# A change to a kernel

A Trainium2 kernel in Tile for eight cores. Each change is traced through the code before it is run; then its result is given, and at the end why.

## The inputs

From the reference program:

~~~python
D_MODEL = 2048
BATCH = 1
SEQ = 512
DEPTH = 1
CHUNK = 64
Q_BLOCK = 2 * CHUNK
MIX_WIDTH = D_MODEL
ATTN_WIDTH = MIX_WIDTH // 2
ATTN_HEADS = 8
ATTN_HEAD_DIM = ATTN_WIDTH // ATTN_HEADS
LRU_WIDTH = MIX_WIDTH - ATTN_WIDTH
LRU_BLOCKS = 8
LRU_BLOCK_DIM = LRU_WIDTH // LRU_BLOCKS
CONV_WIDTH = 4
LRU_C = 8.0
OFF_Q = 0
OFF_K = OFF_Q + ATTN_WIDTH
OFF_V = OFF_K + ATTN_WIDTH
OFF_F = OFF_V + ATTN_WIDTH
OFF_LX = OFF_F + ATTN_HEADS
OFF_LY = OFF_LX + LRU_WIDTH
IN_COLS = OFF_LY + LRU_WIDTH
PEER_HEADS = 8
PEER_N_KEYS = 128
PEER_N_EXPERTS = PEER_N_KEYS * PEER_N_KEYS
PEER_QUERY_DIM = 256
PEER_HALF = PEER_QUERY_DIM // 2
PEER_TOPK = 16
PEER_TOKEN_BLOCK = 128
N_ADA = 6
EPS = 1e-6
kernel_name = 'hymba_fox_rglru_peer_adaln'
_drawn_inputs = setup_float32
def setup_float32(seed: int = 0) -> dict:
    key = jax.random.key(0)
    ks = jax.random.split(key, 26)
    f32 = jnp.float32
    L, D = DEPTH, D_MODEL
    def nrm(k, shape, scale):
        return jax.random.normal(k, shape, f32) * scale
    a0 = jax.random.uniform(ks[12], (L, LRU_WIDTH), f32, 0.9, 0.999) ** (1.0 / LRU_C)
    return {
        'x': nrm(ks[0], (BATCH, SEQ, D), 1.0),
        'c': nrm(ks[1], (BATCH, D), 1.0),
        'w_ada': nrm(ks[2], (L, D, N_ADA * D), 0.5 * D ** -0.5),
        'b_ada': nrm(ks[3], (L, N_ADA * D), 0.01),
        'g_mix': 1.0 + nrm(ks[4], (L, D), 0.05),
        'w_in': nrm(ks[5], (L, D, IN_COLS), D ** -0.5),
        'b_f': jax.random.uniform(ks[6], (L, ATTN_HEADS), f32, 1.0, 4.0),
        'conv_w': nrm(ks[7], (L, CONV_WIDTH, LRU_WIDTH), CONV_WIDTH ** -0.5),
        'conv_b': nrm(ks[8], (L, LRU_WIDTH), 0.01),
        'lru_w_a': nrm(ks[9], (L, LRU_BLOCKS, LRU_BLOCK_DIM, LRU_BLOCK_DIM), LRU_BLOCK_DIM ** -0.5),
        'lru_b_a': nrm(ks[10], (L, LRU_WIDTH), 0.01),
        'lru_w_x': nrm(ks[11], (L, LRU_BLOCKS, LRU_BLOCK_DIM, LRU_BLOCK_DIM), LRU_BLOCK_DIM ** -0.5),
        'lru_b_x': nrm(ks[13], (L, LRU_WIDTH), 0.01),
        'lru_lambda': jnp.log(a0) - jnp.log1p(-a0),
        'g_attn_out': 1.0 + nrm(ks[14], (L, ATTN_WIDTH), 0.05),
        'g_lru_out': 1.0 + nrm(ks[15], (L, LRU_WIDTH), 0.05),
        'w_out': nrm(ks[16], (L, MIX_WIDTH, D), MIX_WIDTH ** -0.5),
        'g_ffn': 1.0 + nrm(ks[17], (L, D), 0.05),
        'peer_w_q': nrm(ks[18], (L, D, PEER_HEADS * PEER_QUERY_DIM), D ** -0.5),
        'peer_k1': nrm(ks[19], (L, PEER_HEADS, PEER_N_KEYS, PEER_HALF), PEER_HALF ** -0.5),
        'peer_k2': nrm(ks[20], (L, PEER_HEADS, PEER_N_KEYS, PEER_HALF), PEER_HALF ** -0.5),
        'peer_u': nrm(ks[21], (L, PEER_N_EXPERTS, D), D ** -0.5),
        'peer_v': nrm(ks[22], (L, PEER_N_EXPERTS, D), 1.0),
        'g_final': 1.0 + nrm(ks[23], (D,), 0.05),
    }
def setup_float32(seed=0):
    import zlib
    import numpy as np
    out = dict(_drawn_inputs(seed))
    spreads = {}
    factors = {'conv_b': 3.893,
     'lru_b_a': 39.652,
     'lru_b_x': 8.0,
     'g_attn_out': 2.847,
     'g_lru_out': 2.672}
    for name, (base, spread) in spreads.items():
        noise = np.random.default_rng([zlib.crc32(name.encode()), seed]).standard_normal(out[name].shape)
        drawn = base * np.exp(spread * noise) if base else spread * noise
        out[name] = __import__('jax').numpy.asarray(drawn.astype(out[name].dtype))
    for name, factor in factors.items():
        out[name] = (out[name] * factor).astype(out[name].dtype)
    return out
def setup_inputs():
    return {k: jnp.asarray(v).astype(jnp.bfloat16) for k, v in setup_float32(0).items()}
~~~

## The kernel

This version passes the check below. Parts that the changes do not touch are left out, as marked.

~~~python
import numpy as np
import concourse.bass as bass
import concourse.tile as tile
from concourse import mybir
F32 = mybir.dt.float32
BF = mybir.dt.bfloat16
U32 = mybir.dt.uint32
ALU = mybir.AluOpType
ACT = mybir.ActivationFunctionType
AX = mybir.AxisListType
GROUPS = [list(range(8))]
A8 = ("core_a", "core_b", "hbm")
EPS = 1e-6
NEG = -1.0e30
def input_shard_spec():
    return {
        "conv_w": (None, None, A8),
        "conv_b": (None, A8),
        "lru_w_a": (None, A8, None, None),
        "lru_b_a": (None, A8),
        "lru_w_x": (None, A8, None, None),
        "lru_b_x": (None, A8),
# ... lines 23 to 32 left out
def _consts():
    p = np.arange(128)
    ident = np.eye(128, dtype=np.float32)
    ones = np.ones((128, 128), np.float32)
    mask = np.where(p[None, :] <= p[:, None], 0.0, NEG).astype(np.float32)
    bs = (p[:, None] % 32 == p[None, :] % 32).astype(np.float32)
    return np.concatenate([ident, ones, mask, bs], 1)
def _consts_bf():
    import ml_dtypes
    p = np.arange(128)
    ident = np.eye(128)
    iota = np.tile(p[None, :], (128, 1)).astype(np.float64)
    m = np.arange(32)
    sela = (p[:, None] % 16 == m[None, :]).astype(np.float64)
    ones = np.ones((128, 32))
    tri = p[:, None] <= p[None, :]
    return np.concatenate([ident, iota, sela, ones, tri, np.ones((128, 128))], 1).astype(ml_dtypes.bfloat16)
def _band():
    import ml_dtypes
    x = np.arange(960)
    return (x[:, None] - 448 == np.arange(64)[None, :]).astype(ml_dtypes.bfloat16)
def kernel(tc, ins, outs):
    nc = tc.nc
    x, c, w_ada, b_ada = ins["x"], ins["c"], ins["w_ada"], ins["b_ada"]
    out = outs[0]
    V, S, G, P = nc.vector, nc.scalar, nc.gpsimd, nc.tensor
# ... lines 59 to 63 left out
    with ExitStack() as es:
# ... lines 65 to 72 left out
        def bank(shape=(128, 512), dt=F32):
            t = ps.tile(list(shape), dt, tag="b", name="pb")
            return t
        def blkt(shape, dt=BF):
            return blk.tile(shape, dt, tag="blk", name="blk")
        cf = cp.tile([128, 512], F32, name="cf")
        cb = cp.tile([128, 576], BF, name="cb")
        c_r = cp.tile([16, 128], BF, name="c_r")
# ... lines 81 to 83 left out
        maskf, bsf = cf[:, 256:384], cf[:, 384:512]
        identb, iotab, sela = cb[:, 0:128], cb[:, 128:256], cb[:, 256:288]
        onesb, trib, allb = cb[:, 288:320], cb[:, 320:448], cb[:, 448:576]
        wada_v = w_ada[0, :, :].rearrange("(k p) (j d) -> p k j d", p=128, j=6)
        def load_ada(j):
            t0 = blkt([128, 8, 256])
            t1 = blkt([128, 8, 256])
            for h, t in ((0, t0), (1, t1)):
                nc.sync.dma_start(out=t[:], in_=wada_v[:, 8 * h:8 * h + 8, j, bass.ds(pid * 256, 256)])
            return t0, t1
        def load_x(i):
            t = blkt([128, 2048])
            nc.sync.dma_start(out=t[:], in_=x[0, 128 * i:128 * i + 128, :])
            xt.append(t)
# ... lines 98 to 102 left out
        brow = cp.tile([1, 6, 256], BF, name="brow")
        nc.sync.dma_start(
            out=brow[:],
            in_=b_ada[0:1, :].rearrange("o (j d) -> o j d", j=6)[:, :, bass.ds(pid * 256, 256)])
        gmixr = cp.tile([1, 256], BF, name="gmixr")
# ... lines 108 to 111 left out
        win = big.tile([128, 16, 641], BF, name="win", tag="S1")
        w_in = ins["w_in"][0, :, :].rearrange("(k p) n -> p k n", p=128)
        def load_win(o, d, n):
            nc.sync.dma_start(out=win[:, :, d:d + n], in_=w_in[:, :, bass.ds(pid * n + o, n)])
        load_win(3080, 256, 128)
        def colload(name, src, n=1):
            t = cp.tile([128, n], BF, name=name + "_b")
            with nc.allow_non_contiguous_dma("small"):
                nc.sync.dma_start(out=t[:], in_=src)
            f = cp.tile([128, n], F32, name=name)
            G.tensor_copy(f[:], t[:])
            return f
        def vec(n):
            return ins[n][0, :].rearrange("(p o) -> p o", o=1)
        lam = colload("lam", vec("lru_lambda"))
        cw = colload("cw", ins["conv_w"][0, :, :].rearrange("i c -> c i"), 4)
# ... lines 128 to 130 left out
        lwa = cp.tile([128, 128], BF, name="lwa")
        nc.sync.dma_start(out=lwa[:], in_=ins["lru_w_a"][0, 0, :, :])
        lwx = cp.tile([128, 128], BF, name="lwx")
# ... lines 134 to 138 left out
        bf8 = cp.tile([1, 1], BF, name="bf8")
        nc.sync.dma_start(out=bf8[:], in_=ins["b_f"][0:1, bass.ds(pid, 1)])
        bf8f = cp.tile([1, 1], F32, name="bf8f")
        G.tensor_copy(bf8f[:], bf8[:])
        load_win(0, 0, 128)
        load_win(1024, 128, 128)
        gat = colload("gat", vec("g_attn_out"))
        glr = colload("glr", vec("g_lru_out"))
        R = big.tile([128, 6, 2048], BF, name="R")
        uT = {}
        PEU = (0, 5, 13, 14, 15)
        def load_u(e):
            if e >= 16:
                return
            src = ins["peer_u"][0, 128 * e:128 * e + 128, :]
            if e in PEU:
                nc.sync.dma_start(out=R[:, e % 4, :], in_=src)
                return
            for a in range(4):
                nc.sync.dma_start(out=R[32 * a:32 * a + 32, e % 4, :].rearrange("p (g f) -> p g f", g=4),
                                  in_=src[:, 512 * a:512 * a + 512].rearrange("(g i) f -> i g f", g=4))
        def transpose_u(e, engines="AA"):
            ur = R[:, e % 4, :]
            ut = blkt([128, 16, 128])
            uT[e] = ut
            if e in PEU:
                S.copy(ut[:].rearrange("p m (r j) -> p m r j", r=8), ur.rearrange("p (r m j) -> p m r j", r=8, m=16))
                for h in range(2):
                    pb = bank([128, 1024], BF)
                    for k in range(8):
                        P.transpose(pb[:, 128 * k:128 * k + 128], ut[:, 8 * h + k, :], identb)
                    (V.tensor_copy if engines[h] == "V" else S.copy)(ut[:, 8 * h:8 * h + 8, :].rearrange("p k e -> p (k e)"), pb[:])
                load_u(e + 4)
        fills = [(e, g) for e in range(16) if e not in PEU for g in range(4)]
        def fill(n):
            for _ in range(n):
                e, g = fills.pop(0)
                if g == 0:
                    transpose_u(e)
                V.transpose(uT[e][:, :, 32 * g:32 * g + 32],
                            R[:, e % 4, 512 * g:512 * g + 512].rearrange("p (r m j) -> p m r j", r=2, m=16))
                if g == 3:
                    load_u(e + 4)
        gffnr = cp.tile([1, 256], BF, name="gffnr")
        nc.sync.dma_start(out=gffnr[:], in_=ins["g_ffn"][0:1, bass.ds(pid * 256, 256)])
        for j in (2, 4, 3, 5):
            ada[j] = load_ada(j)
        wo = [blkt([128, 8, 256]) for _ in range(2)]
        for h in range(2):
            nc.sync.dma_start(out=wo[h][:], in_=ins["w_out"][0, :, :].rearrange("(k p) n -> p k n", p=128)[:, 8 * h:8 * h + 8, :])
        for e in range(4):
            load_u(e)
        xs = big.tile([128, 4, 256], BF, name="xs")
# ... lines 192 to 196 left out
        kks = cp.tile([128, 2, 128], BF, name="kks")
        nc.sync.dma_start(out=kks[:, 0, :], in_=ins["peer_k1"][0, 0, :, :])
        nc.sync.dma_start(out=kks[:, 1, :], in_=ins["peer_k2"][0, 0, :, :])
        selt = cp.tile([128, 4, 64], BF, name="selt")
        nc.sync.dma_start(out=selt[:], in_=band_d[bass.ds(448 - pid * 64, 512), :].rearrange("(i p) t -> p i t", p=128))
        gfr = cp.tile([128, 512], BF, name="gfr")
        for q in range(4):
            nc.sync.dma_start(out=gfr[32 * q:32 * q + 32, :], in_=ins["g_final"][512 * q:512 * q + 512].rearrange("(o f) -> o f", o=1).to_broadcast([32, 512]))
        ms = tc.manual_schedule(engines={mybir.EngineType.PE, mybir.EngineType.Activation, mybir.EngineType.DVE})
        ms.__enter__()
        eps_c = cp.tile([128, 1], F32, name="eps_c")
        V.memset(eps_c[:], EPS)
        def rsqrt_mean(dst, src, n):
            S.activation(dst, src, ACT.Ln, scale=1.0 / n, bias=eps_c[:])
            S.activation(dst, dst, ACT.Exp, scale=-0.5)
        def hilo(src, w, name):
            t = wk.tile([128, 2, w], BF, name=name)
            V.tensor_copy(t[:, 0, :], src)
            V.tensor_sub(t[:, 1, :], src, t[:, 0, :])
            return t
        def spread(out, hl, i, rhs, start=True, stop=True):
            for b in range(2):
                P.matmul(out, lhsT=hl[:, b, i:i + 1].to_broadcast([128, 128]), rhs=rhs,
                         start=start and b == 0, stop=stop and b == 1)
        def allgather(dst, src, pat="R p f -> S p R f"):
            with tc.collective(replica_groups=GROUPS, shared_outs=[dst], sems=1) as cc:
                (rc,) = cc.sems
                inc = cc.remote_dma_broadcast_einops(dst, src, remote_sem=rc, repeat=pat)
                cc.wait_inc(rc, inc, acquire=[dst])
        def alltoall(dst, src, pat):
            with tc.collective(replica_groups=GROUPS, shared_outs=[dst], sems=1) as cc:
                (rc,) = cc.sems
                inc = cc.remote_dma_broadcast_einops(dst, src, remote_sem=rc, rearrange=pat)
                cc.wait_inc(rc, inc, acquire=[dst])
        pc0 = bank([128, 16], BF)
        P.transpose(pc0[:], c_r[:], identb[0:16, 0:16])
        scf = cp.tile([128, 16], F32, name="scf")
        sct = cp.tile([128, 16], F32, name="sct")
        scb = cp.tile([128, 16], BF, name="scb")
        V.tensor_copy(scf[:], pc0[:])
        S.activation(sct[:], scf[:], ACT.Tanh, scale=0.5)
        V.tensor_scalar(sct[:], sct[:], 1.0, 0.5, ALU.add, ALU.mult)
        V.tensor_mul(scb[:], sct[:], scf[:])
        S.preload_act_table_set("natural_log_exp_and_others")
        def mod_mm(j):
            pm = bank([1, 256])
            for k in range(16):
                P.matmul(pm[:], lhsT=scb[:, k:k + 1], rhs=ada[j][k // 8][:, k % 8, :], start=(k == 0), stop=(k == 15))
            return pm
        def mod_scale(dst, pm, j, g):
            r = wk.tile([1, 256], F32, name="modrow")
            V.tensor_tensor(r[:], pm[:], brow[:, j, :], ALU.add)
            V.scalar_tensor_tensor(dst, r[:], 1.0, g, ALU.add, ALU.mult)
        def to_cols(g, j, name):
            pb = bank([128, 2, 8])
            for h in range(2):
                P.matmul(pb[:, h, :], lhsT=g[:, 256 * j + 128 * h:256 * j + 128 * h + 128], rhs=identf[0:8, 0:8],
                         start=True, stop=True)
            t = cp.tile([128, 16], F32, name=name)
            V.tensor_copy(t[:].rearrange("p (r h) -> p h r", h=2), pb[:])
            return t
        m1 = cp.tile([1, 512], F32, name="m1")
        mod_scale(m1[:, 0:256], mod_mm(1), 1, gmixr[:])
        pm0 = mod_mm(0)
        V.tensor_tensor(m1[:, 256:512], pm0[:], brow[:, 0, :], ALU.add)
        g1 = cp.tile([8, 512], F32, name="g1")
        allgather(g1[:], m1[:], "R p f -> S (R p) f")
        ssx = cp.tile([128, 4], F32, name="ssx")
        rsx = cp.tile([128, 4], F32, name="rsx")
        htt = big.tile([128, 16, 512], BF, name="htt", tag="S2")
        ht = [htt[:, k, :] for k in range(16)]
        def x_stat(i):
            junk = big.tile([128, 2048], BF, name="junk", tag="S3")
            r = rsx[:, i:i + 1]
            S.activation(junk[:], xt[i][:], ACT.Square, accum_out=ssx[:, i:i + 1])
            rsqrt_mean(r, ssx[:, i:i + 1], 2048)
            V.tensor_scalar(xt[i][:], xt[i][:], r, None, ALU.mult)
        def x_tr(i, engines):
            for h in range(2):
                pb = bank([128, 8, 128], BF)
                for k in range(8):
                    P.transpose(pb[:, k, :], xt[i][:, 1024 * h + 128 * k:1024 * h + 128 * k + 128], identb)
                (V.tensor_copy if engines[h] == "V" else S.copy)(htt[:, 8 * h:8 * h + 8, 128 * i:128 * i + 128], pb[:])
        x_stat(0)
        x_stat(1)
# ... lines 282 to 294 left out
        sp = cp.tile([128, 4], F32, name="sp")
# ... lines 296 to 302 left out
        hb = cp.tile([128, 2], F32, name="hb")
        V.tensor_scalar(hb[:, 0:1], lba[:], 0.5, None, ALU.mult)
        V.tensor_scalar(hb[:, 1:2], lbx[:], 0.5, None, ALU.mult)
        def proj(d):
            pb = bank()
            for k in range(16):
                P.matmul(pb[:], lhsT=win[:, k, d:d + 128], rhs=ht[k], start=(k == 0), stop=(k == 15))
            return pb
        def ftile(name):
            return tf.tile([128, 512], F32, name=name, tag="f")
        def htile(name):
            return th.tile([128, 512], BF, name=name, tag="h")
        msg = big.tile([128, 2, 520], BF, name="msg")
# ... lines 316 to 344 left out
        bfc = cp.tile([128, 1], F32, name="bfc")
        V.tensor_copy(bfc[:], bfb[:])
        vn = th.tile([128, 4, 128], BF, name="vn", tag="h")
        fc = wk.tile([128, 4], F32, name="fc", bufs=1)
        for i in range(4):
            pb = bank([128, 129])
            for k in range(16):
                P.matmul(pb[:], lhsT=htt[:, k, 128 * i:128 * i + 128], rhs=win[:, k, 512:641], start=(k == 0), stop=(k == 15))
            S.copy(vn[:, i, :], pb[:, 0:128])
            V.tensor_scalar(fc[:, i:i + 1], pb[:, 128:129], bfc[:], None, ALU.add)
        fa = wk.tile([128, 4], F32, name="fa", bufs=1)
        S.activation(fa[:], fc[:], ACT.Abs)
        S.activation(fa[:], fa[:], ACT.Exp, scale=-1.0)
        S.activation(fa[:], fa[:], ACT.Ln, bias=1.0)
        fm = wk.tile([128, 4], F32, name="fm", bufs=1)
        V.tensor_scalar(fm[:], fc[:], 0.0, None, ALU.min)
        nlf = wk.tile([128, 4], F32, name="nlf", bufs=1)
        V.tensor_sub(nlf[:], fa[:], fm[:])
        nls = wk.tile([128, 3], F32, name="nls", bufs=1)
# ... lines 364 to 367 left out
        nsh = hilo(nls[:], 3, "nsh")
        V.scalar_tensor_tensor(tz[:], tz[:], 0.5, thi[:], ALU.mult, ALU.mult)
        hh = ftile("hh")
        V.tensor_tensor_scan(hh[:], aa[:], tz[:], 0.0, ALU.mult, ALU.add)
        V.tensor_mul(hh[:], hh[:], gl[:])
        sql = htile("sql")
        V.tensor_scalar(msg[:, :, 256:512], hh[:].rearrange("p (u t) -> p u t", u=2), glr[:], None, ALU.mult)
        qT, kT = htile("qT"), htile("kT")
        pq = proj(0)
# ... lines 377 to 383 left out
        pk = proj(128)
        S.copy(kT[:], pk[:])
        ncum, ncd = ftile("ncum"), ftile("ncd")
        S.copy(ncum[:], pcum[:])
        for i in range(4):
            V.tensor_add(ncd[:, 128 * i:128 * i + 128], pcum[:, 128 * i:128 * i + 128], maskf)
        PT = [htile(f"PT{j}") for j in range(4)]
# ... lines 391 to 397 left out
        def softmax_a(i):
            n = 128 * (i + 1)
            pb = pl[i]
            lg = ftile("lg")
            if i:
                V.tensor_add(lg[:, 0:n - 128], pb[:, 0:n - 128], ncum[:, 0:n - 128])
            V.tensor_add(lg[:, n - 128:n], pb[:, n - 128:n], ncd[:, n - 128:n])
            mx = wk.tile([128, 4], F32, name="mx", bufs=4)
            V.reduce_max(mx[:, 0:1], lg[:, 0:n], axis=AX.X)
            V.tensor_scalar(mx[:, 1:2], mx[:, 0:1], -1.0, None, ALU.mult)
            pr = ftile("pr")
            S.activation(pr[:, 0:n], lg[:, 0:n], ACT.Exp, bias=mx[:, 1:2], accum_out=mx[:, 2:3])
            return pr, mx
        def softmax_b(i, pr, mx):
            n = 128 * (i + 1)
            V.reciprocal(mx[:, 3:4], mx[:, 2:3])
            p = htile("prb")
            V.tensor_scalar(p[:, 0:n], pr[:, 0:n], mx[:, 3:4], None, ALU.mult)
            pt = bank([128, 512], BF)
            for j in range(i + 1):
                P.transpose(pt[:, 128 * j:128 * j + 128], p[:, 128 * j:128 * j + 128], identb)
            for j in range(i + 1):
                S.copy(PT[j][:, 128 * i:128 * i + 128], pt[:, 128 * j:128 * j + 128])
        mga = cp.tile([1, 768], F32, name="mga")
        mrg = big.tile([128, 2, 8, 520], BF, name="mrg", tag="S3")
        def merge(u):
            po = bank([128, 256])
            for i in (2 * u, 2 * u + 1):
                for j in range(i + 1):
                    P.matmul(po[:, 128 * (i % 2):128 * (i % 2) + 128], lhsT=vn[:, j, :], rhs=PT[j][:, 128 * i:128 * i + 128],
                             start=(j == 0), stop=(j == i))
            V.tensor_scalar(msg[:, u, 0:256], po[:], gat[:], None, ALU.mult)
            sqa = th.tile([128, 256], BF, name="sqa", tag="h")
            S.activation(sqa[:], po[:], ACT.Square)
            pst = bank([128, 4])
            for i in range(2):
                P.matmul(pst[:, 2 + i:3 + i], lhsT=sql[:, 256 * u + 128 * i:256 * u + 128 * i + 128], rhs=onesb[:, 0:1], start=True, stop=True)
            for i in range(2):
                P.matmul(pst[:, i:i + 1], lhsT=sqa[:, 128 * i:128 * i + 128], rhs=onesb[:, 0:1], start=True, stop=True)
            V.tensor_copy(msg[:, u, 512:516], pst[:])
            V.tensor_sub(msg[:, u, 516:520], pst[:], msg[:, u, 512:516])
            allgather(mrg[:, u], msg[:, u])
        m2 = cp.tile([1, 256], F32, name="m2")
        gcol = cp.tile([128, 6], F32, name="gcol")
        s0 = softmax_a(0)
        s1 = softmax_a(1)
        pm2 = mod_mm(2)
        softmax_b(0, *s0)
        softmax_b(1, *s1)
        merge(0)
        s2 = softmax_a(2)
        s3 = softmax_a(3)
        transpose_u(0, "VA")
        pm4 = mod_mm(4)
        softmax_b(2, *s2)
        V.tensor_tensor(mga[:, 0:256], pm2[:], brow[:, 2, :], ALU.add)
        softmax_b(3, *s3)
        mod_scale(mga[:, 256:512], pm4, 4, gffnr[:])
        merge(1)
        xsT = big.tile([128, 2, 512], BF, name="xsT")
        for h in range(2):
            pb = bank([128, 512], BF)
            for i in range(4):
                P.transpose(pb[:, 128 * i:128 * i + 128], xs[:, i, 128 * h:128 * h + 128], identb)
            S.copy(xsT[:, h, :], pb[:])
        es2.close()
        wk = es.enter_context(tc.sbuf_pool(name="wk2", bufs=2, reuse_waits="tile"))
        mid = big.tile([128, 10, 512], F32, name="mid", tag="S1")
        msg2 = big.tile([128, 2, 2, 258], BF, name="msg2")
        mst = wk.tile([128, 2, 4], BF, name="mst", bufs=1)
        zst = wk.tile([128, 2, 8, 4], BF, name="zst", bufs=1)
        x1n = big.tile([128, 4, 256], BF, name="x1n")
        sqx = wk.tile([128, 2, 512], BF, name="sqx", bufs=1)
        zr = big.tile([128, 2, 16, 258], BF, name="zr", tag="S2")
        g2 = cp.tile([8, 256], F32, name="g2")
        def halves(ap):
            return ap.rearrange("p (a t) -> p a t", a=2)
        def wout_stats(u):
            st = wk.tile([128, 4], F32, name="st")
            V.tensor_reduce(st[:], mrg[:, u, :, 512:520].rearrange("p r (t s) -> p s r t", t=2), axis=AX.XY, op=ALU.add)
            rsm = wk.tile([128, 4], F32, name="rsm")
            rsqrt_mean(rsm[:], st[:], 1024)
            return hilo(rsm[:], 4, "rsh")
        def wout_mm(u, h):
            pp = bank([128, 2, 256])
            for a in range(2):
                for r in range(8):
                    P.matmul(pp[:, a, :], lhsT=wo[a][:, r, 128 * h:128 * h + 128], rhs=mrg[:, u, r, 256 * a:256 * a + 256],
                             start=(r == 0), stop=(r == 7))
            return pp
        def wout_scale(u, rsh):
            pb = bank([128, 4, 128])
            for i in range(4):
                spread(pb[:, i, :], rsh, i, identb)
            S.copy(mid[:, 2 + u, :], pb[:].rearrange("p a t -> p (a t)"))
        def wout_post(u, h, pp):
            rsb = halves(mid[:, 2 + u, :])
            x1T = halves(mid[:, u, :])
            t = halves(mid[:, 4 + h, :])
            V.scalar_tensor_tensor(t, pp[:], gcol[:, h:h + 1], rsb, ALU.mult, ALU.mult)
            V.tensor_add(t[:, 0, :], t[:, 0, :], xsT[:, h, 256 * u:256 * u + 256])
            V.tensor_add(x1T[:, h, :], t[:, 0, :], t[:, 1, :])
            S.activation(sqx[:, h, 256 * u:256 * u + 256], x1T[:, h, :], ACT.Square)
            V.tensor_scalar(msg2[:, u, h, 0:256], x1T[:, h, :], gcol[:, 2 + h:3 + h], None, ALU.mult)
        def wout_sums(u):
            ps2 = bank([128, 2])
            for i in range(2):
                for h in range(2):
                    P.matmul(ps2[:, i:i + 1], lhsT=sqx[:, h, 256 * u + 128 * i:256 * u + 128 * i + 128], rhs=onesb[:, 0:1],
                             start=(h == 0), stop=(h == 1))
            V.tensor_copy(mst[:, u, 0:2], ps2[:])
            V.tensor_sub(mst[:, u, 2:4], ps2[:], mst[:, u, 0:2])
        def wout_tail(u, post):
            n = 257 if u == 0 else 256
            with tc.collective(replica_groups=GROUPS, shared_outs=[zst[:, u], zr[:, u]], sems=2) as cc:
                ra, rb = cc.sems
                inc = 0
                for h in range(2):
                    if h:
                        post()
                        wout_sums(u)
                        ia = cc.remote_dma_broadcast_einops(zst[:, u], mst[:, u], remote_sem=ra, repeat="R p f -> S p R f")
                    for a in range(8):
                        inc += cc.remote_dma_broadcast_einops(zr[:, u, 8 * h + a, 0:n], msg2[16 * a:16 * a + 16, u, h, 0:n],
                                                              remote_sem=rb, repeat="R p f -> S (R p) f")
                cc.wait_inc(ra, ia, acquire=[zst[:, u]])
                cc.wait_inc(rb, inc, acquire=[zr[:, u]])
        def mod_cols(a, b):
            pgc = bank([128, 6])
            for j in range(a, b):
                P.matmul(pgc[:, j:j + 1], lhsT=mga[:, 128 * j:128 * j + 128], rhs=onesf[0:1, 0:1], start=True, stop=True)
            V.tensor_copy(gcol[:, a:b], pgc[:, a:b])
        rsh0 = wout_stats(0)
        ppa = wout_mm(0, 0)
        mod_cols(0, 4)
        wout_scale(0, rsh0)
        pm3 = mod_mm(3)
        ppb = wout_mm(0, 1)
        fill(4)
        V.tensor_tensor(mga[:, 512:768], pm3[:], brow[:, 3, :], ALU.add)
        mod_cols(4, 6)
        V.tensor_copy(msg2[:, 0, :, 256:257], gcol[:, 4:6].unsqueeze(2))
        wout_post(0, 0, ppa)
        wout_tail(0, lambda: wout_post(0, 1, ppb))
        rsh1 = wout_stats(1)
        ppa = wout_mm(1, 0)
        wout_scale(1, rsh1)
        ppb = wout_mm(1, 1)
        fill(4)
        wout_post(1, 0, ppa)
        pm5 = mod_mm(5)
        wout_tail(1, lambda: wout_post(1, 1, ppb))
        kkT = cp.tile([128, 2, 128], BF, name="kkT")
        pkk = bank([128, 2, 128], BF)
        for h in range(2):
            P.transpose(pkk[:, h, :], kks[:, h, :], identb)
        S.copy(kkT[:], pkk[:])
        gbias = cp.tile([128, 16], F32, name="gbias")
        qbias = cp.tile([128, 2], F32, name="qbias")
        rs2b = wk.tile([128, 2, 256], BF, name="rs2b", bufs=1)
        def x1_rows(u):
            for i in range(2):
                pb = bank([128, 256])
                for h in range(2):
                    P.transpose(pb[:, 128 * h:128 * h + 128], mid[:, u, 256 * h + 128 * i:256 * h + 128 * i + 128], identf)
                S.copy(x1n[:, 2 * u + i, :], pb[:])
        def h2v(k, u):
            return zr[:, u, k, 0:257 if u == 0 else 256]
        qq = wk.tile([128, 2, 512], BF, name="qq", bufs=1)
        scs = []
        def h2_stats(u):
            st2 = wk.tile([128, 2], F32, name="st2")
            V.tensor_reduce(st2[:], zst[:, u].rearrange("p r (t s) -> p s r t", t=2), axis=AX.XY, op=ALU.add)
            rs2 = wk.tile([128, 2], F32, name="rs2")
            rsqrt_mean(rs2[:], st2[:], 2048)
            return rs2
        def h2_hilo(rs2):
            return hilo(rs2[:], 2, "rs2h")
        def h2_scale(u, rs2h):
            prs = bank([128, 256])
            for i in range(2):
                spread(prs[:, 128 * i:128 * i + 128], rs2h, i, identb)
            S.copy(rs2b[:, u, :], prs[:])
        def h2_apply(u):
            for g in range(4):
                zg = zr[:, u, 4 * g:4 * g + 4, 0:256]
                V.tensor_tensor(zg, zg, rs2b[:, u, :].unsqueeze(1).to_broadcast([128, 4, 256]), ALU.mult)
        def queries_mm(u, hook=None):
            n = 257 - u
            pq = [bank([128, n]) for _ in range(2)]
            for k in range(16):
                for h in range(2):
                    P.matmul(pq[h][:], lhsT=wq[k // 8][:, k % 8, 128 * h:128 * h + 128], rhs=h2v(k, u), start=(k == 0), stop=(k == 15))
                if k == 9 and hook:
                    hook()
            return pq
        def queries_out(u, pq):
            for h in range(2):
                if u == 0:
                    V.tensor_copy(qbias[:, h:h + 1], pq[h][:, 256:257])
                V.tensor_scalar(qq[:, h, 256 * u:256 * u + 256], pq[h][:, 0:256], qbias[:, h:h + 1], None, ALU.add)
        def keys(u):
            for i in (2 * u, 2 * u + 1):
                pb = bank([128, 2, 128])
                for h in range(2):
                    P.matmul(pb[:, h, :], lhsT=qq[:, h, 128 * i:128 * i + 128], rhs=kkT[:, h, :], start=True, stop=True)
                sc = wk.tile([128, 2, 128], F32, name="sc", bufs=4)
                S.copy(sc[:], pb[:])
                scs.append(sc)
        gta = big.tile([128, 16, 512], BF, name="gta", tag="S3")
        def score_mm(e, u):
            pb = bank([128, 257 - u])
            for k in range(16):
                P.matmul(pb[:], lhsT=uT[e][:, k, :], rhs=h2v(k, u), start=(k == 0), stop=(k == 15))
            return pb
        def score_act(e, u, pb):
            if u == 0:
                S.copy(gbias[:, e:e + 1], pb[:, 256:257])
            S.activation(gta[:, e, 256 * u:256 * u + 256], pb[:, 0:256], ACT.Gelu_apprx_tanh, bias=gbias[:, e:e + 1])
        def score(e, u):
            score_act(e, u, score_mm(e, u))
        iotai = iotab[:, 0:16]
        v16 = wk.tile([128, 4, 2, 16], F32, name="v16", bufs=1)
        i16 = wk.tile([128, 4, 2, 16], U32, name="i16", bufs=1)
        vs = wk.tile([128, 4, 16], F32, name="vs", bufs=1)
        ic = wk.tile([128, 4, 16], U32, name="ic", bufs=1)
        info = wk.tile([128, 3, 64], BF, name="info", bufs=1)
        nms = wk.tile([128, 4, 4], F32, name="nms", bufs=1)
        def topk(i):
            sc = scs[i]
            for h in range(2):
                tm = wk.tile([128, 128], F32, name="tm", bufs=1)
                V.max(v16[:, i, h, 0:8], sc[:, h, :])
                V.max_index(i16[:, i, h, 0:8], v16[:, i, h, 0:8], sc[:, h, :])
                V.match_replace(tm[:], v16[:, i, h, 0:8], sc[:, h, :], -3.0e38)
                V.max(v16[:, i, h, 8:16], tm[:])
                V.max_index(i16[:, i, h, 8:16], v16[:, i, h, 8:16], tm[:])
            cd = wk.tile([128, 16, 16], F32, name="cd", bufs=1)
            V.tensor_tensor(cd[:], v16[:, i, 0, :].unsqueeze(2).to_broadcast([128, 16, 16]),
                            v16[:, i, 1, :].unsqueeze(1).to_broadcast([128, 16, 16]), ALU.add)
            cdf = cd[:].rearrange("p a b -> p (a b)")
            tc2 = wk.tile([128, 256], F32, name="tc2", bufs=1)
            V.max(vs[:, i, 0:8], cdf)
            V.max_index(ic[:, i, 0:8], vs[:, i, 0:8], cdf)
            V.match_replace(tc2[:], vs[:, i, 0:8], cdf, -3.0e38)
            V.max(vs[:, i, 8:16], tc2[:])
            V.max_index(ic[:, i, 8:16], vs[:, i, 8:16], tc2[:])
            V.tensor_scalar(nms[:, i, 0:1], vs[:, i, 0:1], -1.0, None, ALU.mult)
            ifl = wk.tile([128, 2, 16], BF, name="ifl")
            V.tensor_copy(ifl[:], i16[:, i])
            au = wk.tile([128, 2, 16], U32, name="au")
            V.tensor_scalar(au[:, 0, :], ic[:, i, :], 4, None, ALU.logical_shift_right)
            V.tensor_scalar(au[:, 1, :], ic[:, i, :], 15, None, ALU.bitwise_and)
            af = wk.tile([128, 2, 16], BF, name="af")
            V.tensor_copy(af[:], au[:])
            oh = wk.tile([128, 2, 16, 16], BF, name="oh")
            for h in range(2):
                for k8 in range(2):
                    V.tensor_tensor(oh[:, h, :, 8 * k8:8 * k8 + 8], iotae[:, 0:16, :],
                                    af[:, h, 8 * k8:8 * k8 + 8].unsqueeze(1).to_broadcast([128, 16, 8]), ALU.is_equal)
            (G if i in (1, 2) else V).tensor_tensor(oh[:], oh[:], ifl[:].unsqueeze(3).to_broadcast([128, 2, 16, 16]), ALU.mult)
            sf = wk.tile([128, 2, 16], F32, name="sf")
            V.tensor_reduce(sf[:], oh[:].rearrange("p h a k -> p h k a"), axis=AX.X, op=ALU.add)
            V.tensor_copy(info[:, 0:2, 16 * i:16 * i + 16], sf[:])
        def topk_softmax():
            ew = wk.tile([128, 4, 16], F32, name="ew", bufs=1)
            for i in range(4):
                S.activation(ew[:, i, :], vs[:, i, :], ACT.Exp, bias=nms[:, i, 0:1], accum_out=nms[:, i, 1:2])
            V.reciprocal(nms[:, :, 2:3], nms[:, :, 1:2])
            V.tensor_tensor(info[:, 2, :].rearrange("p (i k) -> p i k", i=4), ew[:], nms[:, :, 2:3].to_broadcast([128, 4, 16]), ALU.mult)
        iotae = wk.tile([128, 128, 8], BF, name="iotae", bufs=1)
        x1r = wk.tile([128, 4, 256], BF, name="x1r", bufs=1)
        r0 = h2_stats(0)
        fill(1)
        r0 = h2_hilo(r0)
        h2_scale(0, r0)
        V.tensor_tensor(m2[:], pm5[:], brow[:, 5, :], ALU.add)
        fill(1)
        h2_apply(0)
        r1 = h2_stats(1)
        fill(1)
        r1 = h2_hilo(r1)
        pq0 = queries_mm(0, lambda: h2_scale(1, r1))
        fill(1)
        h2_apply(1)
        queries_out(0, pq0)
        pb0 = score_mm(0, 0)
        keys(0)
        pq1 = queries_mm(1)
        queries_out(1, pq1)
        score_act(0, 0, pb0)
        score(0, 1)
        keys(1)
        fill(2)
        V.tensor_copy(iotae[:], iotab.unsqueeze(2).to_broadcast([128, 128, 8]))
        topk(0)
        fill(2)
        x1_rows(0)
        x1_rows(1)
        with tc.collective(replica_groups=GROUPS, shared_outs=[x1r[:], g2[:]], sems=2) as cc:
            ra, rg = cc.sems
            ia = cc.remote_dma_broadcast_einops(x1r[:].rearrange("p i f -> p (i f)"), x1n[:].rearrange("p i f -> p (i f)"),
                                                remote_sem=ra, rearrange="R (S p) f -> S (R p) f")
# ... lines 701 to 703 left out
        W1 = big.tile([128, 10240], BF, name="W1", tag="S1")
# ... lines 705 to 708 left out
        ga2h = cp.tile([8, 256], BF, name="ga2h")
        G.tensor_copy(ga2h[:], g2[:])
        ga2b = big.tile([128, 2048], BF, name="ga2b")
        def ga2_bcast():
            for q in range(4):
                pb = bank()
                for h in range(2):
                    P.matmul(pb[:, 256 * h:256 * h + 256], lhsT=identb[0:8, 2 * q + h:2 * q + h + 1].to_broadcast([8, 128]), rhs=ga2h[:], start=True, stop=True)
                S.copy(ga2b[:, 512 * q:512 * q + 512], pb[:])
        inr = big.tile([128, 8, 192], BF, name="inr")
        def send_info():
            allgather(inr[:], info[:].rearrange("p a b -> p (a b)"))
        tT = []
        wsend = W1[:, 0:8192].rearrange("p (i t) -> p i t", t=64)
        inq = big.tile([128, 12, 8, 16], BF, name="inq")
        def own_tokens():
            V.tensor_copy(inq[:], inr[:].rearrange("p r (a k) -> p a r k", k=16))
            for a in range(3):
                pb = bank([128, 64])
                for i in range(4):
                    P.matmul(pb[:], lhsT=inq[:, 4 * a + i, :, :].rearrange("p r k -> p (r k)"), rhs=selt[:, i, :],
                             start=(i == 0), stop=(i == 3))
                t = wk.tile([128, 64], BF, name=f"tT{a}", bufs=1)
                V.tensor_copy(t[:], pb[:])
                tT.append(t)
        def weights(t8):
            o2 = wk.tile([128, 128, 8], BF, name="o2", bufs=2)
            o1 = wk.tile([128, 128, 8], BF, name="o1", bufs=2)
            tb = [tT[a][:, 8 * t8:8 * t8 + 8].unsqueeze(1).to_broadcast([128, 128, 8]) for a in range(3)]
            V.tensor_tensor(o1[:], iotae[:], tb[0], ALU.is_equal)
            V.tensor_tensor(o2[:], iotae[:], tb[1], ALU.is_equal)
            V.tensor_tensor(o2[:], o2[:], tb[2], ALU.mult)
            for g in range(2):
                pb = bank([128, 4, 128])
                for u in range(4):
                    P.matmul(pb[:, u, :], lhsT=o2[:, :, 4 * g + u], rhs=o1[:, :, 4 * g + u], start=True, stop=True)
                t4 = 2 * t8 + g
                S.copy(wsend[:, :, 4 * t4:4 * t4 + 4], pb[:].rearrange("p t i -> p i t"))
        if True:
            for e in range(1, 16):
                if e == 1:
                    transpose_u(5)
                    topk(1)
                    fill(4)
                if e == 2:
                    topk(2)
                    fill(4)
                if e == 4:
                    topk(3)
                    fill(8)
                if e == 6:
                    topk_softmax()
                    send_info()
                if e == 7:
                    fill(8)
                if e == 8:
                    own_tokens()
                    ga2_bcast()
                    fill(4)
                if e in (10, 11, 12):
                    transpose_u(e + 3)
                if 9 <= e < 13:
                    for t8 in range(2 * (e - 9), 2 * (e - 8)):
                        weights(t8)
                score(e, 0)
                score(e, 1)
        wrc = R[:, 0:4, :].rearrange("p a (b i t) -> p (a b) i t", b=2, i=16)
        alltoall(R[:, 0:4, :].rearrange("p a (b f) -> p (a b) f", b=2), wsend.rearrange("p (s i) t -> p s (i t)", s=8),
                 "R p S f -> S p R f")
        for e0, e1 in ((0, 12), (12, 16)):
            for r in range(8):
                gs = gta[:, e0:e1, 64 * r:64 * r + 64]
                V.tensor_tensor(gs, gs, wrc[:, r, e0:e1, :], ALU.mult)
        vt = []
        for e in range(16):
            if e < 13:
                t = blkt([128, 2048])[:]
            elif e < 15:
                t = R[:, e - 9, :]
            else:
                t = wk.tile([128, 2048], BF, name="v15", bufs=1)[:]
# ... lines 790 to 792 left out
        def expert_out(i, w, hook=None):
# ... lines 794 to 796 left out
            def evac(q):
                c = c0 + 512 * q
                V.tensor_mul(pcr[:, i % 2, c:c + 512], py[q][:], ga2b[:, c:c + 512])
            def mm(e, q):
                P.matmul(py[q][:], lhsT=gta[:, e, 128 * i:128 * i + 128], rhs=vt[e][:, c0 + 512 * q:c0 + 512 * q + 512],
                         start=(e == 0), stop=(e == 15))
            def send(a, b):
                alltoall(pcr[:, 2 + i % 2, a:b], pcr[:, i % 2, a:b], "R (S p) f -> S (R p) f")
            if last:
                for q in range(2):
# ... lines 807 to 811 left out
                    send(c0 + 512 * q, c0 + 512 * q + 512)
            else:
                for e in range(16):
                    for q in range(2):
# ... lines 816 to 822 left out
        def finish_a(i):
            ry = pcr[:, 2 + i % 2, :]
            pf = bank()
            for q in range(4):
                P.matmul(pf[32 * q:32 * q + 32, :], lhsT=sela, rhs=ry[:, 512 * q:512 * q + 512], start=True, stop=True,
                         tile_position=(0, 32 * q))
            xx = wk.tile([128, 512], F32, name="xx", bufs=1)
            jk = wk.tile([128, 512], BF, name="jk", bufs=1)
            fs = wk.tile([128, 4], F32, name="fs")
            for h in range(2):
                c = slice(256 * h, 256 * h + 256)
                V.tensor_add(xx[:, c], pf[:, c], x1f[:, i, c])
                S.activation(jk[:, c], xx[:, c], ACT.Square, accum_out=fs[:, h:h + 1])
            V.tensor_mul(xx[:], xx[:], gfr[:])
            fst[i] = (xx, fs)
        def finish_b(i):
# ... lines 839 to 843 left out
            fo = wk.tile([128, 512], BF, name="fo", bufs=1)
            V.tensor_scalar(fo[:, 0:320], xx[:, 0:320], fs[:, 2:3], None, ALU.mult)
            S.mul(fo[:, 320:512], xx[:, 320:512], fs[:, 2:3])
            fr = big.tile([128, 8, 512], BF, name="fr", tag="S2")
# ... lines 848 to 857 left out
        if True:
            for i in range(4):
                expert_out(i, 0)
                if i:
                    finish_a(i - 1)
                expert_out(i, 1, (lambda: finish_b(i - 1)) if i else None)
            finish_a(3)
            finish_b(3)
        ms.__exit__(None, None, None)
~~~

## The check

Each version is built for the chip and then run in the instruction-level simulator with its race detector on. The run must end, and the outputs must be finite and agree with the reference within bounds. A version can fail by a data race, a semaphore race, a deadlock, NaN or inf, wrong values, a read of memory that it has not written, or a refusal by the build. The simulator fills memory that was never written with NaN and refuses most reads of bytes that still belong to an earlier tile. Tile gives a tile its slot at its first write; tiles of one tag take their slots in the order in which the code first writes them, while other ready work may be reordered; a deadlock over slots is found when the kernel is built.

## Change 1, to the kernel above

~~~diff
--- before.py
+++ after.py
@@ -146,7 +146,7 @@
         glr = colload("glr", vec("g_lru_out"))
         R = big.tile([128, 6, 2048], BF, name="R")
         uT = {}
-        PEU = (0, 5, 13, 14, 15)
+        PEU = (1, 5, 7, 8)
         def load_u(e):
             if e >= 16:
                 return
@@ -157,25 +157,31 @@
             for a in range(4):
                 nc.sync.dma_start(out=R[32 * a:32 * a + 32, e % 4, :].rearrange("p (g f) -> p g f", g=4),
                                   in_=src[:, 512 * a:512 * a + 512].rearrange("(g i) f -> i g f", g=4))
-        def transpose_u(e, engines="AA"):
-            ur = R[:, e % 4, :]
-            ut = blkt([128, 16, 128])
-            uT[e] = ut
-            if e in PEU:
-                S.copy(ut[:].rearrange("p m (r j) -> p m r j", r=8), ur.rearrange("p (r m j) -> p m r j", r=8, m=16))
-                for h in range(2):
-                    pb = bank([128, 1024], BF)
-                    for k in range(8):
-                        P.transpose(pb[:, 128 * k:128 * k + 128], ut[:, 8 * h + k, :], identb)
-                    (V.tensor_copy if engines[h] == "V" else S.copy)(ut[:, 8 * h:8 * h + 8, :].rearrange("p k e -> p (k e)"), pb[:])
+        def block(e):
+            if e not in uT:
+                uT[e] = blkt([128, 16, 128])
+            return uT[e]
+        def permute(e, q):
+            S.copy(block(e)[:, 4 * q:4 * q + 4, :].rearrange("p m (r j) -> p m r j", r=8),
+                   R[:, e % 4, :].rearrange("p (r m j) -> p m r j", r=8, m=16)[:, 4 * q:4 * q + 4])
+            if q == 3:
                 load_u(e + 4)
+        def transpose_q(e, q):
+            pb = bank([128, 512], BF)
+            for k in range(4):
+                P.transpose(pb[:, 128 * k:128 * k + 128], uT[e][:, 4 * q + k, :], identb)
+            S.copy(uT[e][:, 4 * q:4 * q + 4, :].rearrange("p k e -> p (k e)"), pb[:])
+        def transpose_u(e):
+            for q in range(4):
+                permute(e, q)
+                if q:
+                    transpose_q(e, q - 1)
+            transpose_q(e, 3)
         fills = [(e, g) for e in range(16) if e not in PEU for g in range(4)]
         def fill(n):
             for _ in range(n):
                 e, g = fills.pop(0)
-                if g == 0:
-                    transpose_u(e)
-                V.transpose(uT[e][:, :, 32 * g:32 * g + 32],
+                V.transpose(block(e)[:, :, 32 * g:32 * g + 32],
                             R[:, e % 4, 512 * g:512 * g + 512].rearrange("p (r m j) -> p m r j", r=2, m=16))
                 if g == 3:
                     load_u(e + 4)
@@ -446,14 +452,20 @@
         softmax_b(1, *s1)
         merge(0)
         s2 = softmax_a(2)
+        permute(1, 0)
+        permute(1, 1)
         s3 = softmax_a(3)
-        transpose_u(0, "VA")
+        fill(1)
         pm4 = mod_mm(4)
+        transpose_q(1, 0)
+        transpose_q(1, 1)
+        pm3 = mod_mm(3)
         softmax_b(2, *s2)
         V.tensor_tensor(mga[:, 0:256], pm2[:], brow[:, 2, :], ALU.add)
         softmax_b(3, *s3)
         mod_scale(mga[:, 256:512], pm4, 4, gffnr[:])
         merge(1)
+        V.tensor_tensor(mga[:, 512:768], pm3[:], brow[:, 3, :], ALU.add)
         xsT = big.tile([128, 2, 512], BF, name="xsT")
         for h in range(2):
             pb = bank([128, 512], BF)
@@ -477,6 +489,8 @@
             V.tensor_reduce(st[:], mrg[:, u, :, 512:520].rearrange("p r (t s) -> p s r t", t=2), axis=AX.XY, op=ALU.add)
             rsm = wk.tile([128, 4], F32, name="rsm")
             rsqrt_mean(rsm[:], st[:], 1024)
+            return rsm
+        def wout_hilo(rsm):
             return hilo(rsm[:], 4, "rsh")
         def wout_mm(u, h):
             pp = bank([128, 2, 256])
@@ -527,23 +541,28 @@
             for j in range(a, b):
                 P.matmul(pgc[:, j:j + 1], lhsT=mga[:, 128 * j:128 * j + 128], rhs=onesf[0:1, 0:1], start=True, stop=True)
             V.tensor_copy(gcol[:, a:b], pgc[:, a:b])
-        rsh0 = wout_stats(0)
+        rs0 = wout_stats(0)
+        fill(1)
+        rsh0 = wout_hilo(rs0)
+        mod_cols(0, 6)
+        V.tensor_copy(msg2[:, 0, :, 256:257], gcol[:, 4:6].unsqueeze(2))
         ppa = wout_mm(0, 0)
-        mod_cols(0, 4)
         wout_scale(0, rsh0)
-        pm3 = mod_mm(3)
         ppb = wout_mm(0, 1)
-        fill(4)
-        V.tensor_tensor(mga[:, 512:768], pm3[:], brow[:, 3, :], ALU.add)
-        mod_cols(4, 6)
-        V.tensor_copy(msg2[:, 0, :, 256:257], gcol[:, 4:6].unsqueeze(2))
+        fill(2)
         wout_post(0, 0, ppa)
+        permute(1, 2)
+        permute(1, 3)
+        transpose_q(1, 2)
+        transpose_q(1, 3)
         wout_tail(0, lambda: wout_post(0, 1, ppb))
-        rsh1 = wout_stats(1)
+        rs1 = wout_stats(1)
+        fill(1)
+        rsh1 = wout_hilo(rs1)
         ppa = wout_mm(1, 0)
         wout_scale(1, rsh1)
         ppb = wout_mm(1, 1)
-        fill(4)
+        fill(2)
         wout_post(1, 0, ppa)
         pm5 = mod_mm(5)
         wout_tail(1, lambda: wout_post(1, 1, ppb))
@@ -623,7 +642,8 @@
         ic = wk.tile([128, 4, 16], U32, name="ic", bufs=1)
         info = wk.tile([128, 3, 64], BF, name="info", bufs=1)
         nms = wk.tile([128, 4, 4], F32, name="nms", bufs=1)
-        def topk(i):
+        ohs = {}
+        def topk_a(i):
             sc = scs[i]
             for h in range(2):
                 tm = wk.tile([128, 128], F32, name="tm", bufs=1)
@@ -655,9 +675,11 @@
                 for k8 in range(2):
                     V.tensor_tensor(oh[:, h, :, 8 * k8:8 * k8 + 8], iotae[:, 0:16, :],
                                     af[:, h, 8 * k8:8 * k8 + 8].unsqueeze(1).to_broadcast([128, 16, 8]), ALU.is_equal)
-            (G if i in (1, 2) else V).tensor_tensor(oh[:], oh[:], ifl[:].unsqueeze(3).to_broadcast([128, 2, 16, 16]), ALU.mult)
+            ohs[i] = oh
+            (G if i else V).tensor_tensor(oh[:], oh[:], ifl[:].unsqueeze(3).to_broadcast([128, 2, 16, 16]), ALU.mult)
+        def topk_b(i):
             sf = wk.tile([128, 2, 16], F32, name="sf")
-            V.tensor_reduce(sf[:], oh[:].rearrange("p h a k -> p h k a"), axis=AX.X, op=ALU.add)
+            V.tensor_reduce(sf[:], ohs[i][:].rearrange("p h a k -> p h k a"), axis=AX.X, op=ALU.add)
             V.tensor_copy(info[:, 0:2, 16 * i:16 * i + 16], sf[:])
         def topk_softmax():
             ew = wk.tile([128, 4, 16], F32, name="ew", bufs=1)
@@ -672,26 +694,23 @@
         r0 = h2_hilo(r0)
         h2_scale(0, r0)
         V.tensor_tensor(m2[:], pm5[:], brow[:, 5, :], ALU.add)
+        h2_apply(0)
         fill(1)
-        h2_apply(0)
         r1 = h2_stats(1)
         fill(1)
         r1 = h2_hilo(r1)
         pq0 = queries_mm(0, lambda: h2_scale(1, r1))
-        fill(1)
         h2_apply(1)
         queries_out(0, pq0)
         pb0 = score_mm(0, 0)
         keys(0)
+        score_act(0, 0, pb0)
         pq1 = queries_mm(1)
+        V.tensor_copy(iotae[:], iotab.unsqueeze(2).to_broadcast([128, 128, 8]))
+        fill(1)
+        topk_a(0)
         queries_out(1, pq1)
-        score_act(0, 0, pb0)
         score(0, 1)
-        keys(1)
-        fill(2)
-        V.tensor_copy(iotae[:], iotab.unsqueeze(2).to_broadcast([128, 128, 8]))
-        topk(0)
-        fill(2)
         x1_rows(0)
         x1_rows(1)
         with tc.collective(replica_groups=GROUPS, shared_outs=[x1r[:], g2[:]], sems=2) as cc:
@@ -747,29 +766,33 @@
         if True:
             for e in range(1, 16):
                 if e == 1:
-                    transpose_u(5)
-                    topk(1)
+                    topk_b(0)
+                    fill(5)
+                    topk_a(1)
+                if e == 2:
+                    keys(1)
+                    fill(1)
+                    topk_b(1)
+                    topk_a(2)
+                if e in (3, 5, 6):
+                    transpose_u({3: 5, 5: 7, 6: 8}[e])
+                if e == 4:
                     fill(4)
-                if e == 2:
-                    topk(2)
-                    fill(4)
-                if e == 4:
-                    topk(3)
-                    fill(8)
-                if e == 6:
+                    topk_b(2)
+                    topk_a(3)
+                    fill(1)
+                    topk_b(3)
                     topk_softmax()
                     send_info()
-                if e == 7:
-                    fill(8)
-                if e == 8:
+                if e == 6:
+                    fill(7)
+                if e == 9:
                     own_tokens()
                     ga2_bcast()
-                    fill(4)
-                if e in (10, 11, 12):
-                    transpose_u(e + 3)
-                if 9 <= e < 13:
-                    for t8 in range(2 * (e - 9), 2 * (e - 8)):
+                if 10 <= e < 14:
+                    for t8 in range(2 * (e - 10), 2 * (e - 9)):
                         weights(t8)
+                    fill(min(4 + e // 11, len(fills)))
                 score(e, 0)
                 score(e, 1)
         wrc = R[:, 0:4, :].rearrange("p a (b i t) -> p (a b) i t", b=2, i=16)
@@ -828,6 +851,8 @@
                          tile_position=(0, 32 * q))
             xx = wk.tile([128, 512], F32, name="xx", bufs=1)
             jk = wk.tile([128, 512], BF, name="jk", bufs=1)
+            if i == 0:
+                S.preload_act_table_set("natural_log_exp_and_others")
             fs = wk.tile([128, 4], F32, name="fs")
             for h in range(2):
                 c = slice(256 * h, 256 * h + 256)
~~~

### Trace

1. Hunks in order.
 - `PEU` becomes (1, 5, 7, 8); `load_u` picks its R layout by it.
 - `transpose_u` splits into `block`, `permute(e, q)` and `transpose_q(e, q)`, using tag "blk", `R[:, e % 4, :]` and [128, 512] BF banks. `fill` now calls `block(e)`.
 - Softmax section: `permute(1, 0..1)`, `fill(1)`, `transpose_q(1, 0..1)`, and `mod_mm(3)` moved up, with its add after `merge(1)`.
 - `wout_stats` returns `rsm`; `wout_hilo` is new.
 - Wout section: `mod_cols(0, 6)` at once; fills of 1, 2, 1, 2; the rest of block 1.
 - `topk` becomes `topk_a`/`topk_b` through `ohs`; G also takes i = 3.
 - h2 section: fewer fills; `score_act(0, 0)`, `iotae` and `topk_a(0)` move up; `keys(1)` leaves.
 - Expert loop rescheduled.
 - A table preload in `finish_a(0)`.

2. Does the number of fills still match? `fills` has 12 blocks (0, 2, 3, 4, 6, 9 to 15) of 4 each, 48. Softmax gives 1; wout 2, 4, 5, 7; h2 8, 9, 10, then 11 after `iotae`. In the loop: e=1 gives 16, e=2 17, e=4 21 and 22, e=6 29. At e=10, `4 + e // 11` is 4, giving 33. At 11, 12 and 13 it is 5, giving 38, 43, 48. The list is emptied exactly and `pop(0)` never meets an empty list.

3. Is each `uT[e]` complete before its score? Block 0 ends at fill 4 and `score_mm(0, 0)` follows fill 10. Block 1 gets quarters 0 and 1 in softmax, 2 and 3 in wout, before e=1. Block 2 ends at 8, 3 at 12, 4 at 16, all by e=1. Block 5 is made at e=3; block 6 ends at 20, inside e=4; 7 is made at e=5, 8 at e=6. Block 9 ends at 24 and 10 at 28, both inside e=6. Block 11 ends at 32 (e=10), 12 at 36 (e=11), 13 at 40 (e=12), 14 and 15 at 44 and 48 (e=13). In each case the code writes the block before `score(e, 0)`.

4. Is each R slot loaded, in the right layout, before it is read? Slot 0: block 0 ends at fill 4, which issues `load_u(4)`, read at 13; that ends at 16 with `load_u(8)`, permuted at e=6, whose q=3 loads 12, read at 33. Slot 1: `permute(1, 3)` loads 5; `permute(5, 3)` at e=3 loads 9, read at 21 in e=4; fill 24 loads 13. Slot 2: fill 8 loads 6, read at 17; fill 20 loads 10, read at 25; fill 28 loads 14, read at 41. Slot 3: fill 12 loads 7, permuted at e=5, which loads 11, read at 29 in e=6; fill 32 loads 15, read at 45. Each load comes after the last read of the previous block and before its own first read in code. The test `e in PEU` is the same list in `load_u` and `fills`, so 1, 5, 7 and 8 arrive plain and the others split.

5. Do the quarters produce the same arrangement? Out is `[:, 4q:4q+4, :]` as p m r j, shape [128, 4, 8, 16]; in is the same m range of `(r m j)`. For q=0, m is 0 to 3; for q=3, 12 to 15. Chunk m holds features 256r + 16m + j, which matches `zr`, where chunk 8h+a is filled from `msg2[16 * a:16 * a + 16, u, h, ...]` over eight ranks. In `transpose_q` PE reads four chunks into `pb` and `S.copy` overwrites the same four afterwards; Tile orders that write behind the reads. Four bf16 transposes occupy 1024 bytes of one bank, at even, aligned unit steps. The Trainium skill's PSUM page warns that such transposes pair two-byte elements and clear bits; with aligned even runs and no accumulation neither does harm.

6. Could tag "blk" run out? Its bufs line is left out. New first-write order is 1, 0, 2, 3, 4, 6, 5, 9, 7, 8, 10 to 15. At `fill(1)` in softmax the live tiles are `ada` 4, 3, 5 (six), `wo` (two), `wq` (two, taking it as one of these tiles, its lines being left out), and uT 1 and 0: twelve. The final `vt` list holds thirteen blk tiles at once, as every `expert_out(i, ...)` reads all `vt[e]`, so the pool has at least 13. In the loop at e=6, twelve uT are allocated and six scored, so six live; then fewer. No uT block waits for a later release.

7. Could PSUM banks run out? `pm3` is now held from before `softmax_b(2)` until after `merge(1)`. Beside it are `pm2`, `pm4` and a `pt`, later `po` and `pst`; `pl` banks are already read by `softmax_a`. The two `transpose_q` banks are emptied by ACT copies placed before `softmax_b`. At most about five are live in code order. In h2, `pq1` is held across `topk_a(0)`, which takes no bank. Even eight banks are never all demanded by code order.

8. Does `mod_cols(0, 6)` read a complete `mga`? `[0:256]` is written from `pm2`, `[256:512]` by `mod_scale`, `[512:768]` by the DVE add after `merge(1)`; all precede it. Columns 0 to 5 of `pgc` are all written before the copy. `gcol[:, 4:6]` then feeds `msg2[:, 0, :, 256:257]` before `wout_tail(0)`. Closed.

9. Are the split helpers fed? `rs0` and `rs1` are consumed before another `rsm` could recycle two buffers. `ohs[i]`: a(0), b(0), a(1), b(1), a(2), b(2), a(3), b(3); one live `oh` at a time against bufs of 2. G's in-place multiply for i = 3 reads SBUF only, and its reduce in `topk_b(3)` is a tracked dependency. `iotae` is copied before `topk_a(0)`, and `keys(0)` has put scs 0 and 1 in place by then. `keys(1)` at e=2 appends 2 and 3 before `topk_a(2)`; `qq` was filled by `queries_out(1)`. All four `info` parts precede `send_info()` at e=4.

10. Are later consumers in order? `own_tokens` at e=9 follows `send_info`; `weights` covers t8 0 to 7 over e = 10 to 13, all of `wsend`, before the alltoall. The alltoall overwrites `R[:, 0:4]`, whose last local read is fill 48 at e=13, earlier in code and declared through `shared_outs`. `h2_apply(0)` still follows `h2_scale(0)`.

11. Does the preload leave a wrong table? ACT is a strict FIFO in the Trainium skill's ScalarE page, and the Gelu work precedes `finish_a(0)`. The same named set is already preloaded early. The page warns of garbage on a missing function, but Square and the copies are the cheap filler it describes, and loads are placed before each activation needing one. No fault shows; parts of `finish_b` are left out.

12. Weighing: no fault was found. The riskiest new access is the reordered reuse of R with blocks 7 and 8 taken out of fill order; `if q == 3: load_u(e + 4)` inside `permute`, with fill counts 24 to 33, closes it. What remains is unprinted pool sizes. The forecast is a pass.

Verdict before the run: it passes the check (chance of passing: 88 in 100).

### Result

The version passed the check.

## Why change 1 passed

A near version read memory that it had not written, or went out of bounds:

~~~text
concourse.bass_interp.WorkerFailure: Worker process crashed during simulation: 1 (exit code 1), 2 (exit code 1), 3 (exit code 1), 4 (exit code 1), 5 (exit code 1), 6 (exit code 1), 7 (exit code 1), 8 (exit code 1)
Worker 1 raised RuntimeError: Attempt to read data for sbuf tensor blk_2309 (id: 238) accessed memory that's potentially conflicting with
- blk_1035 (line 77, id: 139)
(The other workers' errors are in this exception's `raised`, and on stderr.)
~~~

From that version to this one:

~~~diff
--- before.py
+++ after.py
@@ -793,5 +793,5 @@
                     for t8 in range(2 * (e - 10), 2 * (e - 9)):
                         weights(t8)
-                    fill(min(4, len(fills)))
+                    fill(min(4 + e // 11, len(fills)))
                 score(e, 0)
                 score(e, 1)
~~~

The place that broke in the near version is the supply of `fill` calls. Nothing checks that `fills` is empty after the loop, so the counts in the code must add up. The twelve blocks not in `PEU` give 48 entries. The calls give 11 before the expert loop, then 5, 1, 5 and 7 at e = 1, 2, 4 and 6, which is 29. `fill(min(4 + e // 11, len(fills)))` adds 4, 5, 5, 5 at e = 10 to 13: 48. Block 15 owns entries 45 to 48, so it is whole before `score(15, 0)`.

The near version's `fill(min(4, len(fills)))` gives 16 there and stops at 45. Only `uT[15][:, :, 0:32]` is written. `score_mm` reads `uT[e][:, k, :]`, all 128 columns, so 96 still hold an earlier tile's bytes. The message says just that: a read of `blk_2309` "potentially conflicting with" `blk_1035`. The message does not name `uT[15]`, but that is the only "blk" tile which the changed line leaves partly written. Only this line differs between the versions.

The deciding rule comes from the stated check and the message: a slot taken at a tile's first write does not make its other bytes readable.

On a chip. No chip run of this version is shown, and a pass in the simulator leaves that open.

The trace in hindsight. Step 2 decided it, summing the calls to 48; step 3 placed blocks 14 and 15 before their scores. Both recount correctly.

Step 11 cites the ScalarE page. "strict FIFO in the Trainium skill's ScalarE page": the PSUM and TensorE pages say so. "Square and the copies are the cheap filler it describes": its filler list is relu, copy, identity and abs.

Step 6 guessed that `wq` shares the tag and left the pool size unseen. Step 7's "about five" is an estimate. Step 12 ranked R reuse as riskiest, though the near run failed on the fill count. The pass settles the slot and bank doubts; nothing shown says that the simulator checks which table set is active.

To carry over. When work is popped from a list in hand-placed portions and the portions are moved or a `min(..., len(...))` guards them, add up every call against the list's length, since a shortfall leaves the last tile partly unwritten without any error where it happens.
